# A change to a kernel

A Trainium2 kernel in raw Bass. Each change is traced through the code before it is run; then its result is given, and at the end why.

## The inputs

From the reference program:

~~~python
D_MODEL = 1024
BATCH = 1
SEQ = 256
DEPTH = 1
MOBA_HEADS = 8
MOBA_HEAD_DIM = 64
MOBA_BLOCK = 256
MOBA_TOPK = 3
MOBA_Q_CHUNK = 64
RG_WIDTH = D_MODEL
RG_BLOCKS = 16
RG_BLOCK_DIM = RG_WIDTH // RG_BLOCKS
RG_CONV = 4
RG_C = 8.0
RG_A_MIN = 0.9
RG_A_MAX = 0.999
DIFF_HEADS = 4
DIFF_HEAD_DIM = 64
DIFF_Q_BLOCK = 128
D_FF = 2816
FFN_CONV = 3
N_BRANCHES = 3
RMS_EPS = 1e-6
MOBA_WIDTH = MOBA_HEADS * MOBA_HEAD_DIM
DIFF_QK_WIDTH = DIFF_HEADS * 2 * DIFF_HEAD_DIM
DIFF_V_WIDTH = DIFF_HEADS * 2 * DIFF_HEAD_DIM
IN_WIDTHS = (MOBA_WIDTH, MOBA_WIDTH, MOBA_WIDTH, DIFF_QK_WIDTH, DIFF_QK_WIDTH, DIFF_V_WIDTH, RG_WIDTH, RG_WIDTH, N_BRANCHES * D_MODEL)
IN_COLS = sum(IN_WIDTHS)
_first_inputs = first_inputs
_narrow_inputs = first_inputs
DEPTH_2 = 2
POOL_WINDOWS = (2, 4, 8, 16)
N_POOL_GROUPS = 4
POOL_GROUP_DIM = D_MODEL // 16
POOL_WIDTH = N_POOL_GROUPS * POOL_GROUP_DIM
HEAD_DIM = 64
N_Q_HEADS = D_MODEL // 128
N_KV_HEADS = 2
GROUP = N_Q_HEADS // N_KV_HEADS
def setup_inputs(seed=0):
    out = dict(first_inputs(seed))
    for name, value in second_inputs(seed + 1).items():
        if name != "x":
            out[name + "_2"] = value
    return out
def setup_inputs(seed=0):
    import zlib
    import numpy as np
    out = dict(_drawn_inputs(seed))
    spreads = {}
    factors = {'pool_scale_2': 3.643, 'attn_sinks_2': 8.0}
    for name, (base, spread) in spreads.items():
        noise = np.random.default_rng([zlib.crc32(name.encode()), seed]).standard_normal(out[name].shape)
        drawn = base * np.exp(spread * noise) if base else spread * noise
        out[name] = jnp.asarray(drawn.astype(out[name].dtype))
    for name, factor in factors.items():
        out[name] = (out[name] * factor).astype(out[name].dtype)
    return out
~~~

## The kernel

This version passes the check below. Parts that the changes do not touch are left out, as marked.

~~~python
import math
from contextlib import ExitStack
import numpy as np
import concourse.bass as bass
from concourse import mybir
P = 128
S = 256
DM = 1024
KT = DM // P
HD = 64
FF = 2816
FT = FF // P
UPT = 2 * FT
NQT = S // P
LAYERS2 = 2
MOBA_H, DIFF_H = 8, 4
ALPHA = (2 * LAYERS2) ** 0.25
RMS_EPS, LN_EPS = 1e-6, 1e-5
LAM_INIT = 0.8 - 0.6 * math.exp(-0.3 * 0)
MASKED = -1e30
RING = 3
WIN1, MERGE1 = 64, 16
WIN2, MERGE2 = 38, 8
DOWN_PARTS = (8, 7, 7)
DOWN = KT * len(DOWN_PARTS)
# ... lines 26 to 46 left out
UNITS, START = unit_table()
# ... lines 48 to 63 left out
CONST = {"ident": 0, "swap": P, "alibi": 2 * P, "slide": 5 * P, "count": 8 * P, "freq": 8 * P + 2 * S}
NCONST = CONST["freq"] + 1
# ... lines 66 to 69 left out
    diag = np.where(k <= q, (k - q) * 8.0, MASKED)
# ... lines 71 to 75 left out
        col = CONST["count"] + (g // 2) * S
# ... lines 77 to 139 left out
SLOTS = schedule()
def build(nc, args, out):
# ... lines 142 to 144 left out
    with ctx:
        def sb(name, shape, dt=f32, stack=ctx):
            return stack.enter_context(nc.sbuf_tensor(name, shape, dt))
        def sem(name):
            return ctx.enter_context(nc.semaphore(name))
# ... lines 150 to 152 left out
        xhi = sb("xhi", [P, KT, S], r32)
# ... lines 154 to 159 left out
        const = sb("const", [P, NCONST])
        ones = sb("ones", [P, P])
        ipos = sb("ipos", [P, S], i32)
        soft = sb("soft", [P, 5, KT])
        lamdot = sb("lamdot", [P, HD])
        vec = sb("vec", [P, NCOLS])
        prob = sb("prob", [P, 4, 3 * P])
        probT = sb("probT", [P, 2, 3 * P])
# ... lines 168 to 174 stand in the diff
        with ExitStack() as two:
            u2 = sb("u2", [P, 44, S], stack=two)
        fhi = sb("fhi", [P, FT, S], r32)
        flo = sb("flo", [P, FT, S], r32)
        dev = sb("dev", [P, KT, S])
# ... lines 180 to 185 stand in the diff
        va = u1[:, 64:68, :].rearrange("p a s -> p (a s)").rearrange("p (h n) -> p h n", h=2)
        vc = u1[:, 68:72, :].rearrange("p a s -> p (a s)").rearrange("p (h n) -> p h n", h=2)
        K2, V2, Q2, XC, GB, GC, GATE2, VT2 = 0, 1, 2, 8, 10, 12, 14, 38
# ... lines 189 to 194 stand in the diff
        def cst(name, n):
            return const[:, CONST[name]:CONST[name] + n]
        ident, swap = cst("ident", P), cst("swap", P)
# ... lines 198 to 204 stand in the diff
        ones_set = sem("ones_set")
        dve_chain, act_chain, pool_chain = sem("dve_chain"), sem("act_chain"), sem("pool_chain")
        scored, logits, expd, weighted, turned, turn_read, valued, out_hi, out_read = (
            sem(n) for n in ("scored", "logits", "expd", "weighted", "turned", "turn_read", "valued", "out_hi", "out_read"))
# ... lines 209 to 218 stand in the diff
        conv_start, tap1, conv_done = sem("conv_start"), sem("tap1"), sem("conv_done")
        gelued, product, f_hi, f_lo = sem("gelued"), sem("product"), sem("f_hi"), sem("f_lo")
        branch_read, merged, m_hi, m_lo = sem("branch_read"), sem("merged"), sem("m_hi"), sem("m_lo")
        diff_sq, diff_sum, diff_root, diff_y, diff_hi, diff_lo = (
            sem(n) for n in ("diff_sq", "diff_sum", "diff_root", "diff_y", "diff_hi", "diff_lo"))
        copied = sem("copied")
        angles, sines, roped, lam_exp, prep = sem("angles"), sem("sines"), sem("roped"), sem("lam_exp"), sem("prep")
        pooled, pool_y, pool_hi, pool_lo = sem("pooled"), sem("pool_y"), sem("pool_hi"), sem("pool_lo")
        gconv, gconv_hi, gconv_lo = sem("gconv"), sem("gconv_hi"), sem("gconv_lo")
        stored = sem("stored")
        block = ctx.enter_context(nc.Block())
        def wait(eng, s, base, it=0, per=0):
            if isinstance(it, int):
                if base + it * per > 0:
                    eng.wait_ge(s, base + it * per)
            else:
                eng.wait_ge(s, it * per + base)
        def repeat(eng, name, count, per, body, peel_first=False):
            rounds = count // per
            lo, hi = (1 if peel_first else 0), rounds - 1
            n0 = START[name]
            for i in range(lo * per):
                body(n0 + i, i, 0)
            if hi > lo:
                with eng.Fori(lo, hi) as it:
                    for i in range(per):
                        body(n0 + i, i, it)
            for i in range(hi * per, count):
                body(n0 + i, i, 0)
# ... lines 248 to 265 left out
        def tile(ten, t, it=0, per=0):
            return ten[:, t:t + 1, :] if isinstance(it, int) else ten[:, bass.ds(it * per + t, 1), :]
# ... lines 268 to 270 left out
        def as_tile(ap):
            return ap.rearrange("p (o s) -> p o s", o=1)
# ... lines 273 to 305 left out
        def branch_part(base, t, branch):
            if branch == 0:
                return merged_tile(base, t)
            return tmp[:, 2 * (t % 2) + branch - 1, :]
        def merged_tile(base, t):
            return u1[:, XR + t, :] if base == 0 else u2[:, 42 + t % 2, :]
        def gate_tile(l, branch, t):
            return u1[:, GATE1 + branch * KT + t, :] if l is None else u2[:, GATE2 + branch * KT + t, :]
        NORMS = ("mix", "ffn", "final", "ln10", "ln20", "ln11", "ln21")
# ... lines 315 to 326 stand in the diff
                wait(sp, split_lo, n - RING + 1, it, per)
                tiles = per // len(DOWN_PARTS) if array.startswith("w_down") else per
                src = args[array][t:t + 1] if isinstance(it, int) else args[array][bass.ds(it * tiles + t, 1)]
                sp.dma_start(raw[:, n % RING, 0:blocks * P], src[:, :, first * P:(first + blocks) * P].rearrange(
                    "o p n -> (o p) n")).then_inc(arrived[n % RING], 16)
            def loads(name, count, per):
# ... lines 333 to 339 stand in the diff
            for n in range(RING, WIN1 + MERGE1):
                load(n)
            loads("wout1", KT, 3)
            loads("up1", UPT, 6)
            loads("down1", DOWN, 6)
            for l in range(LAYERS2):
# ... lines 346 to 351 left out
            for t in range(KT):
                sp.wait_ge(normed, XIN["ln21"] + t + 1)
                sp.dma_start(out[:, t, :], x[:, t, :]).then_inc(stored, 16)
            sp.wait_ge(stored, 16 * KT)
        @block.gpsimd
        def _(pool):
            count = [0]
            def link(ins):
                count[0] += 1
                ins.then_inc(pool_chain, 1)
                pool.wait_ge(pool_chain, count[0])
# ... lines 363 to 398 left out
            STEPS = {"scores": step_scores, "pool_sums": step_pool_sums, "rg_input": step_rg_input, "rg_scan": step_rg_scan}
# ... lines 400 to 403 left out
            def ffn(f, name):
# ... lines 405 to 408 left out
                def body(n, i, it):
# ... lines 410 to 413 left out
                    wait(pool, gelued, p + 1, it, 3)
                    wait(pool, f_lo, p - 2, it, 3)
                    pool.tensor_tensor(tile(fprod, t % 3), tile(ugate, t % 3), tile(uval, t % 3), ALU.mult).then_inc(product, 1)
# ... lines 417 to 420 left out
            def merge(base, units):
                for t in range(KT):
                    m = merged_tile(base, t)
                    for branch in (2, 1):
                        done = units * t + (1 if units == 2 and branch == 2 else units)
                        pool.wait_ge(branch_read, BRANCH_BASE[base] + done)
                        ins = pool.tensor_tensor(m, m, branch_part(base, t, branch), ALU.add)
                        if branch == 1:
# ... lines 429 to 443 stand in the diff
                if n >= len(UNITS):
                    return
                blocks = UNITS[n][3]
# ... lines 447 to 460 stand in the diff
                act.wait_ge(act_chain, sqrt_loads[0])
# ... lines 462 to 474 stand in the diff
            norm_hi("mix", dev)
            hi_part(1)
            hi_part(2)
            def step_prepare_sines():
                act.wait_ge(angles, 1)
                act.activation(rope_cs[:, 1, :], tmp[:, 0, :], ACT.Sin).then_inc(sines, 1)
                act.activation(rope_cs[:, 0, :], tmp[:, 0, :], ACT.Sin, scale=0.5).then_inc(sines, 1)
                act.wait_ge(prep, 2)
                act.activation(small[:, SP2:SP2 + KT], small[:, SP2:SP2 + KT], ACT.Exp, scale=-1.0).then_inc(lam_exp, 1)
                act.activation(small[:, LAMS + 2:LAMS + 4], small[:, LAMS:LAMS + 2], ACT.Exp).then_inc(lam_exp, 1)
            def step_turn_v(which, half):
                u = MISC[("turn_v", which, half)]
                act.wait_ge(misc_done, u + 1)
                act.activation((va, vc)[which][:, half, :], ps_misc[:], ACT.Copy).then_inc(misc_read, 1)
# ... lines 489 to 492 left out
            def step_scores(j):
# ... lines 494 to 498 left out
                if j >= 16:
                    sk = (j - 16) % 8
                    e = act.activation(small[:, SINK + 2 * s:SINK + 2 * s + 2], small[:, NEGM + 2 * s:NEGM + 2 * s + 2], ACT.Exp,
                                       bias=col(f"sinks{(j - 16) // 8}", sk))
# ... lines 503 to 575 left out
            for n in range(WIN1):
                act.wait_ge(unit_done, n + 1)
                ps = bank_of(n)[:, 0:S]
                if 24 <= n < 32:
                    t = n - 24
                    act.activation(u1[:, XR + t, :], ps, ACT.Identity, scale=col("rg_conv", 5 * t + 3),
                                   bias=col("rg_conv", 5 * t + 4)).then_inc(conv_start, 1)
                elif n < 40:
                    act.activation(u1[:, n if n < 24 else RGATE + n - 32, :], ps, ACT.Copy).then_inc(copied, 1)
                else:
                    act.activation(u1[:, GATE1 + n - 40, :], ps, ACT.Tanh, scale=0.5,
                                   bias=small[:, HBG + n - 40:HBG + n - 39]).then_inc(copied, 1)
                steps(n, WIN1 - 1)
            def merge(first, per_tile, base):
                for t in range(KT + 1):
                    if t < KT:
                        for u in range(per_tile):
                            hi_part(first + per_tile * t + u + 2)
                    t -= 1
                    if t < 0:
                        continue
# ... lines 597 to 624 stand in the diff
                    act.activation(tile(fhi, t, it, 3), tile(fprod, t % 3), ACT.Copy).then_inc(f_hi, 1)
                def body(n, i, it):
                    hi_part(n + 2, it, 6)
                    p, r = FT * f + i // 2, (i // 2) % 3
                    wait(act, unit_done, n + 1, it, 6)
                    wait(act, product, p - 2, it, 3)
                    ps, dst = bank_of(RESULT[name] + i)[:, 0:S], (ugate, uval)[i % 2][:, r, :]
                    if silu:
                        act.activation(dst, ps, ACT.Copy, scale=tap(cols, 3, 2, i, it)).then_inc(conv_start, 1)
# ... lines 634 to 636 left out
                    if i % 2:
                        wait(act, conv_done, KT + 2 * p + 1, it, 6)
                        act.activation(ugate[:, r, :], ugate[:, r, :], ACT.Silu if silu else ACT.Gelu_apprx_tanh).then_inc(gelued, 1)
                    elif i or not isinstance(it, int):
# ... lines 641 to 651 stand in the diff
                first = START[f"win2{l}"]
                hi_part(first + 2)
                for i in range(WIN2):
                    n = first + i
                    act.wait_ge(unit_done, n + 1)
                    ps = bank_of(RESULT[f"win2{l}"] + i)[:, 0:S]
                    if i < 14:
                        if i in (6, 7):
                            dst = pads[:, 0, i - 6, 16:16 + S]
                        else:
                            dst = u2[:, i, :]
                        act.activation(dst, ps, ACT.Copy).then_inc(copied, 1)
                    else:
# ... lines 665 to 680 stand in the diff
                w = slice(block * P, (block + 1) * P)
                pe.matmul(ps, whi[:, slot, w], hi, start=first, stop=False)
                pe.matmul(ps, whi[:, slot, w], lo, start=False, stop=False)
                return pe.matmul(ps, wlo[:, slot, w], hi, start=False, stop=last)
            def begin(n, result, it=0, per=0, rper=0):
                wait(pe, split_lo, n + 1, it, per)
                if result is not None and result >= 2:
                    ahead = 0 if isinstance(it, int) else rper
                    done, count = FREE[result - 2 + ahead]
                    wait(pe, done, count - ahead, it, rper)
            def plain(n, result, ps, it=0, per=0, rper=0, ready=None):
                begin(n, result, it, per, rper)
                for k in range(KT):
                    if ready is not None:
# ... lines 695 to 709 stand in the diff
                wait(pe, misc_read, u)
                for t in range(4):
                    mm = pe.transpose(ps_misc[:, t * P:(t + 1) * P], u1[:, (VA, VC)[which] + t, half * P:(half + 1) * P], ident)
                mm.then_inc(misc_done, 1)
            def step_turn_v2(l):
                u = MISC[("turn_v2", l)]
                pe.wait_ge(copied, copies_before(l) + 2)
                wait(pe, misc_read, u)
                for half in range(NQT):
                    mm = pe.transpose(ps_misc[:, half * P:(half + 1) * P], u2[:, V2, half * P:(half + 1) * P], ident)
                mm.then_inc(misc_done, 1)
# ... lines 721 to 771 left out
            def step_rg_gates(t):
# ... lines 773 to 777 left out
                for g in range(2):
                    mm = pe.matmul(ps_misc[:, g * S:(g + 1) * S], rgw[:, g * KT + t, :], u1[:, XR + t, :], start=True, stop=True,
                                   skip_group_check=True)
                mm.then_inc(misc_done, 1)
            def step_pool_mix(l):
# ... lines 783 to 785 left out
                for t in range(2):
                    mm = pe.matmul(ps_misc[:, t * S:(t + 1) * S], poolw[:, 2 * l + t, :], u2[:, 39 + t, :], start=True, stop=True,
                                   skip_group_check=True)
                mm.then_inc(misc_done, 1)
            STEPS = {"turn_v": step_turn_v, "turn_v2": step_turn_v2, "rope": step_rope, "scores": step_scores,
# ... lines 791 to 796 left out
            def merge(first, result, units, ready):
                n, r = first, result
                for t in range(KT):
                    for parts in units:
# ... lines 801 to 805 left out
                        for which, (y, blocks) in enumerate(parts):
                            ps = branch_bank(r, which, t)
                            for k in range(blocks):
                                mm = product_of(ps, n % RING, b, yhi[:, y + k, :], ylo[:, y + k, :], k == 0, k == blocks - 1)
# ... lines 810 to 828 stand in the diff
                    k0 = sum(DOWN_PARTS[:part])
                    if t == 0 and isinstance(it, int):
                        pe.wait_ge(f_lo, FT * f + k0 + DOWN_PARTS[part])
                    for k in range(DOWN_PARTS[part]):
# ... lines 833 to 849 stand in the diff
                    pe.wait_ge(load_const, 16)
# ... lines 851 to 859 stand in the diff
                    r = RESULT[name] + i
                    plain(START[name] + i, r, bank_of(r)[:, 0:S], ready=(x_lo, XPART["ln20" if l else "final"]) if i == 0 else None)
# ... lines 862 to 872 stand in the diff
            def link(ins):
                count[0] += 1
                ins.then_inc(dve_chain, 1)
                dve.wait_ge(dve_chain, count[0])
            def lo_part(n, it=0, per=0):
# ... lines 878 to 880 left out
                wait(dve, split_hi, n + 1, it, per)
                dve.tensor_tensor(wlo[:, n % RING, w], raw[:, n % RING, w], whi[:, n % RING, w].bitcast(f32), ALU.subtract) \
# ... lines 883 to 919 stand in the diff
            lo_part(2)
            neg, z, z2, poly = (soft[:, i, :] for i in range(4))
            def step_prepare_scalars():
                for at, name, n in ((HBA, "rg_b_a", KT), (HBX, "rg_b_x", KT), (HBG, "b_gate", 3 * KT)):
                    dve.tensor_scalar(small[:, at:at + n], col(name, 0, n), 0.5, None, ALU.mult)
# ... lines 925 to 929 left out
                dve.tensor_tensor(small[:, SP2:SP2 + KT], neg, col("rg_lambda", 0, KT), ALU.max).then_inc(prep, 1)
            def step_prepare_turns():
                dve.wait_ge(load_pos, 16)
                dve.wait_ge(load_const, 16)
# ... lines 934 to 1066 left out
            STEPS = {"prepare_scalars": step_prepare_scalars, "prepare_turns": step_prepare_turns,
                     "prepare_angles": step_prepare_angles, "prepare_series": step_prepare_series,
                     "prepare_sum": step_prepare_sum, "prepare_softplus": step_prepare_softplus,
                     "prepare_cosines": step_prepare_cosines, "scores": step_scores, "weights": step_weights, "values": step_values,
# ... lines 1071 to 1083 stand in the diff
                    dve.wait_ge(m_hi, base + t + 1)
                    dve.scalar_tensor_tensor(xlo[:, t, :], merged_tile(base, t), 0.5, xhi[:, t, :].bitcast(f32), ALU.mult,
                                             ALU.subtract).then_inc(m_lo, 1)
                n, r = first, result
                for t in range(KT):
                    for unit, branches in enumerate(units):
# ... lines 1090 to 1093 left out
                        if t >= 2:
                            dve.wait_ge(merged, base + t - 1)
                        for which, branch in enumerate(branches):
                            ins = dve.scalar_tensor_tensor(branch_part(base, t, branch), gate_tile(l, branch, t), 1.0,
                                                           branch_bank(r, which, t), ALU.add, ALU.mult)
                        ins.then_inc(branch_read, 1)
                        n, r = n + 1, r + 1
                split(KT - 1)
            def residual(name, t, n, alpha, bank, it=0, per=0, tiles=0):
# ... lines 1103 to 1112 stand in the diff
                    q = KT + UPT * f + i
                    dst = (ugate, uval)[i % 2][:, (i // 2) % 3, :]
                    ps = bank_of(RESULT[name] + i)
                    wait(dve, conv_start, q + 1, it, 6)
                    dve.scalar_tensor_tensor(dst[:, 1:], ps[:, 0:S - 1], tap(cols, width, 1, i, it), dst[:, 1:], ALU.mult, ALU.add) \
                        .then_inc(tap1, 1)
                    wait(dve, tap1, q - KT + 1, it, 6)
# ... lines 1120 to 1131 stand in the diff
                    ps, xr = bank_of(n), u1[:, XR + t, :]
                    dve.wait_ge(conv_start, t + 1)
                    for back in (1, 2):
                        link(dve.scalar_tensor_tensor(xr[:, back:], ps[:, 0:S - back], col("rg_conv", 5 * t + 3 - back), xr[:, back:],
                                                      ALU.mult, ALU.add))
                    dve.scalar_tensor_tensor(xr[:, 3:], ps[:, 0:S - 3], col("rg_conv", 5 * t), xr[:, 3:], ALU.mult, ALU.add) \
# ... lines 1138 to 1158 stand in the diff
    for _ in range(4):
        e = math.floor(math.log2(rest)) - 9
# ... lines 1161 to 1234 left out
    args = {n: nc.dram_tensor(f"in_{n}", a.shape, mybir.dt.from_np(a.dtype), kind="ExternalInput").ap() for n, a in arrays.items()}
# ... lines 1236 to 1239 left out
~~~

## The check

Each version is built for the chip and then run in the instruction-level simulator with its race detector on. The run must end, and the outputs must be finite and agree with the reference within bounds. A version can fail by a data race, a semaphore race, a deadlock, NaN or inf, wrong values, a read of memory that it has not written, or a refusal by the build. The simulator fills memory that was never written with NaN and refuses most reads of bytes that still belong to an earlier tile. The race detector takes semaphore waits and drains, with what follows from them, as order. Queue order serves between TensorE's matmuls and transposes, except in the row-tile case below; on another engine it does not order a compute instruction's write after an earlier compute instruction's read, whatever the distance. It also counts as data races, when nothing orders them, two engines on one PSUM bank and 32-partition quadrant, reads included; two matmuls from different row tiles of one tiling mode into one bank and quadrant; and two Pool instructions in which different Q7 cores both read or both write the same 16 partitions, the cores being counted from each operand's start partition. A wait on an engine's compute instruction covers its earlier compute instructions. Most reads of SBUF or PSUM bytes last written under another tensor's name are refused, padding included.

## Change 1, to the kernel above

~~~diff
--- before.py
+++ after.py
@@ -168,7 +168,8 @@
         table = sb("table", [P, 2, 3 * P])
         rope_cs = sb("rope_cs", [P, 2, S])
         tmp = sb("tmp", [P, 4, S])
-        root = sb("root", [P, S])
+        acc = sb("acc", [P, 2, S])
+        stats = sb("stats", [P, 10])
         small = sb("small", [P, 96])
         with ExitStack() as one:
             u1 = sb("u1", [P, 72, S], stack=one)
@@ -180,6 +181,8 @@
         ugate = sb("ugate", [P, 3, S])
         uval = sb("uval", [P, 3, S])
         fprod = sb("fprod", [P, 3, S])
+        mean_rows = fprod[:, 2, :]
+        diag = fprod[:, 0:2, :]
         pads = sb("pads", [P, 4, 2, 16 + S])
         zpad = sb("zpad", [P, 2, 2 + S])
         QA, KA, VA, QC, KC, VC, XR, RGATE, GATE1 = 0, 4, 8, 12, 16, 20, 24, 32, 40
@@ -189,6 +192,9 @@
         NEGM, ROWSUM, RECIP, SINK = 0, 8, 16, 24
         LAMS, NLAM, G08, HBA, HBX, SP2 = 32, 37, 38, 40, 48, 56
         HBG = 64
+        DEVIATION, INVERSE, NMEAN, MEAN2, VAR = 0, 2, 4, 6, 8
+        def statistic(c, n=2):
+            return stats[:, c:c + n]
         def col(name, i=0, n=1):
             a = COLS[name] + i
             return vec[:, a:a + n]
@@ -198,7 +204,11 @@
         bank = [ctx.enter_context(nc.psum_tensor(f"bank{i}", [P, 512], f32)) for i in range(8)]
         unit_bank = bank[0:3]
         ps_score, ps_turn, ps_out, ps_stat, ps_misc = bank[3:8]
-        load_x, load_vec, load_const, load_rg, load_pos = (sem(n) for n in ("load_x", "load_vec", "load_const", "load_rg", "load_pos"))
+        square_sums, dev_sums = ps_misc[:, 0:2], ps_misc[:, 2:4]
+        spread_inverse, spread_mean, shift_sum = ps_misc[:, S:2 * S], ps_stat[:, S:2 * S], ps_stat[:, 0:S]
+        load_vec, load_const, load_rg, load_pos, load_ident = (
+            sem(n) for n in ("load_vec", "load_const", "load_rg", "load_pos", "load_ident"))
+        load_x = [sem(f"load_x{i}") for i in range(KT // 2)]
         arrived = [sem(f"arrived{i}") for i in range(RING)]
         split_hi, split_lo = sem("split_hi"), sem("split_lo")
         unit_done = sem("unit_done")
@@ -209,10 +219,14 @@
         tabled = sem("tabled")
         vt_turned, vt_read = sem("vt_turned"), sem("vt_read")
         misc_done, misc_read = sem("misc_done"), sem("misc_read")
-        squared, summed, rooted, inverted = sem("squared"), sem("summed"), sem("rooted"), sem("inverted")
+        squared, dve_squared, summed, rooted, inverted, spread = (
+            sem(n) for n in ("squared", "dve_squared", "summed", "rooted", "inverted", "spread"))
         normed, x_hi, x_lo = sem("normed"), sem("x_hi"), sem("x_lo")
         res_new = sem("res_new")
-        centred, dev_squared, square_used, scaled = (sem(n) for n in ("centred", "dev_squared", "square_used", "scaled"))
+        shift_ready, centred, dev_squared, scaled = (sem(n) for n in ("shift_ready", "centred", "dev_squared", "scaled"))
+        added_q, added_d = sem("added_q"), sem("added_d")
+        dev_summed, mean_ready, mean_spread, mean_copied, var_ready, recentred, mean_squared = (
+            sem(n) for n in ("dev_summed", "mean_ready", "mean_spread", "mean_copied", "var_ready", "recentred", "mean_squared"))
         rg_tanh, rg_in, rg_root, rg_hidden, rg_hi, rg_lo, rg_gelu = (
             sem(n) for n in ("rg_tanh", "rg_in", "rg_root", "rg_hidden", "rg_hi", "rg_lo", "rg_gelu"))
         rg_recip, rg_driven, rg_state = sem("rg_recip"), sem("rg_driven"), sem("rg_state")
@@ -315,12 +329,21 @@
         XIN = {n: KT * i for i, n in enumerate(NORMS)}
         XPART = XIN
         SUM = {n: i + 1 for i, n in enumerate(NORMS)}
-        SQ = {"mix": 0, "ffn": KT, "final": 2 * KT}
+        SQ = {"mix": 0, "ffn": KT // 2, "final": KT // 2 + KT}
+        ACCQ = {n: (KT - 1) * i for i, n in enumerate(NORMS[1:])}
         LNI = {"ln10": 0, "ln20": 1, "ln11": 2, "ln21": 3}
         RES = {"ffn": 0, "final": KT, "ln10": 2 * KT, "ln20": 3 * KT, "ln11": 4 * KT, "ln21": 5 * KT}
+        def deviations_due(t):
+            return [] if t < 2 else [0, 1, 2] if t == 2 else [t]
+        def deviations_due_down(t, it):
+            if not isinstance(it, int):
+                return [t - 2]
+            return [] if t < 2 else [4, 5, 6] if t == KT - 2 else [7]
         @block.sync
         def _(sp):
-            sp.dma_start(x[:], args["x"]).then_inc(load_x, 16)
+            for i in range(KT // 2):
+                sp.dma_start(x[:, 2 * i:2 * i + 2, :], args["x"][:, 2 * i:2 * i + 2, :]).then_inc(load_x[i], 16)
+            sp.dma_start(ident, args["const"][:, 0:P]).then_inc(load_ident, 16)
             sp.dma_start(vec[:], args["vec"]).then_inc(load_vec, 16)
             def load(n, it=0, per=0):
                 array, t, first, blocks = UNITS[n]
@@ -333,7 +356,7 @@
                 repeat(sp, name, count, per, lambda n, i, it: load(n, it, per))
             for n in range(RING):
                 load(n)
-            sp.dma_start(const[:], args["const"]).then_inc(load_const, 16)
+            sp.dma_start(const[:, P:], args["const"][:, P:]).then_inc(load_const, 16)
             sp.dma_start(ipos[:], args["positions"]).then_inc(load_pos, 16)
             sp.dma_start(rgw[:], args["rg_w"]).then_inc(load_rg, 16)
             sp.dma_start(poolw[:], args["pool_w"]).then_inc(load_rg, 16)
@@ -429,15 +452,41 @@
                             ins.then_inc(merged, 1)
                         else:
                             link(ins)
+            def add_tile(which, t, sums, src, done, base):
+                if t == 0:
+                    pool.tensor_copy(acc[:, sums, :], src).then_inc(done, 1)
+                else:
+                    pool.wait_ge(done, base + t)
+                    pool.tensor_tensor(acc[:, sums, :], acc[:, sums, :], src, ALU.add).then_inc(done, 1)
+            def add_squares(which):
+                for t in range(KT - 1):
+                    pool.wait_ge(squared, SQ[which] + t + 1)
+                    add_tile(which, t, 0, dev[:, t, :], added_q, ACCQ[which])
+            def layer_norm(which):
+                i = LNI[which]
+                for t in range(KT - 1):
+                    pool.wait_ge(centred, KT * i + t + 1)
+                    add_tile(which, t, 1, dev[:, t, :], added_d, (KT - 1) * i)
+                    pool.wait_ge(dev_squared, KT * i + t + 1)
+                    add_tile(which, t, 0, tmp[:, t % 2, :], added_q, ACCQ[which])
+                pool.wait_ge(mean_copied, i + 1)
+                for t in range(1, KT):
+                    if t == KT - 1:
+                        pool.wait_ge(dev_squared, KT * (i + 1))
+                    pool.tensor_tensor(dev[:, t, :], dev[:, t, :], mean_rows, ALU.add).then_inc(recentred, 1)
             for n in range(WIN1):
                 steps(n)
             merge(0, 2)
+            add_squares("ffn")
             ffn(0, "up1")
+            add_squares("final")
             for l in range(LAYERS2):
                 for n in range(START[f"win2{l}"], START[f"merge2{l}"]):
                     steps(n)
                 merge(KT * (1 + l), 1)
+                layer_norm(f"ln1{l}")
                 ffn(1 + l, f"up2{l}")
+                layer_norm(f"ln2{l}")
         @block.scalar
         def _(act):
             def hi_part(n, it=0, per=0):
@@ -447,14 +496,16 @@
                 wait(act, arrived[n % RING], 16 * (n // RING + 1), it, 16 * per // RING)
                 wait(act, unit_done, n - RING + 1, it, per)
                 act.activation(whi[:, n % RING, 0:blocks * P], raw[:, n % RING, 0:blocks * P], ACT.Copy).then_inc(split_hi, 1)
-            def norm_squares(src, which, t):
-                act.activation(dev[:, t, :], src, ACT.Square).then_inc(squared, 1)
-            def norm_root(which, eps, second=False):
-                if second:
-                    act.wait_ge(square_used, KT * (LNI[which] + 1))
+            def norm_root(which, eps):
+                if which in LNI:
+                    act.wait_ge(mean_spread, LNI[which] + 1)
+                    act.activation(mean_rows, spread_mean, ACT.Copy).then_inc(mean_copied, 1)
+                    act.wait_ge(var_ready, LNI[which] + 1)
+                    src, scale = statistic(VAR), 1.0
                 else:
                     act.wait_ge(summed, SUM[which])
-                act.activation(root[:], (ps_misc if second else ps_stat)[:, 0:S], ACT.Sqrt, scale=1.0 / DM, bias=eps_col(eps)).then_inc(rooted, 1)
+                    src, scale = square_sums, 1.0 / DM
+                act.activation(statistic(DEVIATION), src, ACT.Sqrt, scale=scale, bias=eps_col(eps)).then_inc(rooted, 1)
             def load_sqrt():
                 act.activation(small[:, 90:91], small[:, 92:93], ACT.Sqrt).then_inc(act_chain, 1)
                 sqrt_loads[0] += 1
@@ -462,13 +513,20 @@
             sqrt_loads = [0]
             def eps_col(eps):
                 return small[:, 92:93] if eps == RMS_EPS else small[:, 93:94]
+            def norm_affine(which, last):
+                g, b = which[:3] + "_g" + which[3], which[:3] + "_b" + which[3]
+                for t in range(KT):
+                    act.wait_ge(scaled, KT * LNI[which] + t + 1)
+                    if not last:
+                        act.activation(xhi[:, t, :], dev[:, t, :], ACT.Identity, scale=col(g, t), bias=col(b, t)).then_inc(x_hi, 1)
+                    act.activation(x[:, t, :], dev[:, t, :], ACT.Identity, scale=col(g, t), bias=col(b, t)).then_inc(normed, 1)
             def norm_hi(which, src):
                 for t in range(KT):
                     act.wait_ge(normed, XIN[which] + t + 1)
                     act.activation(xhi[:, t, :], src[:, t, :], ACT.Copy).then_inc(x_hi, 1)
-            act.wait_ge(load_x, 16)
-            for t in range(KT):
-                norm_squares(x[:, t, :], "mix", t)
+            for t in range(0, KT, 2):
+                act.wait_ge(load_x[t // 2], 16)
+                act.activation(dev[:, t, :], x[:, t, :], ACT.Square).then_inc(squared, 1)
             act.wait_ge(prep, 1)
             hi_part(0)
             norm_root("mix", RMS_EPS)
@@ -597,28 +655,36 @@
                     act.wait_ge(merged, base + t + 1)
                     act.activation(xhi[:, t, :], merged_tile(base, t), ACT.Copy, scale=0.5).then_inc(m_hi, 1)
             merge(START["merge1"], 2, 0)
-            def wout(first, which, base, square):
+            def square_deviation(which, t, it=0):
+                wait(act, centred, KT * LNI[which] + t + 1, it, 2)
+                if t >= 2 or not isinstance(it, int):
+                    wait(act, added_q, ACCQ[which] + t - 1, it, 2)
+                act.activation(as_tile(tmp[:, t % 2, :]), tile(dev, t, it, 2), ACT.Square).then_inc(dev_squared, 1)
+            def wout(first, which):
                 for t in range(KT):
                     hi_part(first + t + 2)
                     if t == 0:
                         load_sqrt()
-                    if square:
-                        act.wait_ge(res_new, base + t + 1)
-                        norm_squares(x[:, t, :], which, t)
-            def down(name, which, base, square):
+                    if which in LNI:
+                        for u in deviations_due(t):
+                            square_deviation(which, u)
+                    else:
+                        act.wait_ge(res_new, RES[which] + t + 1)
+                        act.activation(dev[:, t, :], x[:, t, :], ACT.Square).then_inc(squared, 1)
+            def down(name, which):
                 def body(n, i, it):
                     hi_part(n + 2, it, 6)
-                    if square and i % 3 == 2:
-                        t = i // 3
-                        wait(act, res_new, base + t + 1, it, 2)
+                    t = i // 3
+                    if i % 3 < 2:
+                        return
+                    if which in LNI:
+                        for u in deviations_due_down(t, it):
+                            square_deviation(which, u, it)
+                    else:
+                        wait(act, res_new, RES[which] + t + 1, it, 2)
                         act.activation(tile(dev, t, it, 2), tile(x, t, it, 2), ACT.Square).then_inc(squared, 1)
                 load_sqrt()
-                repeat(act, name, DOWN, 6, body)
-            def layer_norm_squares(which):
-                for t in range(KT):
-                    act.wait_ge(centred, KT * LNI[which] + t + 1)
-                    wait(act, square_used, KT * LNI[which] + t - 3)
-                    act.activation(tmp[:, t % 4, :], dev[:, t, :], ACT.Square).then_inc(dev_squared, 1)
+                repeat(act, name, DOWN, 6, body, peel_first=True)
             def ffn(f, name, cols, silu):
                 def high(t, it=0):
                     wait(act, product, FT * f + t + 1, it, 3)
@@ -641,11 +707,11 @@
                         high(i // 2 - 1, it)
                 repeat(act, name, UPT, 6, body, peel_first=True)
                 high(FT - 1)
-            wout(START["wout1"], "ffn", RES["ffn"], True)
+            wout(START["wout1"], "ffn")
             norm_root("ffn", RMS_EPS)
             norm_hi("ffn", dev)
             ffn(0, "up1", "ffn_1", False)
-            down("down1", "final", RES["final"], True)
+            down("down1", "final")
             norm_root("final", RMS_EPS)
             norm_hi("final", x)
             for l in range(LAYERS2):
@@ -665,16 +731,13 @@
                         act.activation(u2[:, i, :], ps, ACT.Tanh, scale=0.5).then_inc(copied, 1)
                     steps(n, first + WIN2 - 1)
                 merge(START[f"merge2{l}"], 1, KT * (1 + l))
-                wout(START[f"wout2{l}"], None, 0, False)
-                layer_norm_squares(f"ln1{l}")
-                norm_root(f"ln1{l}", LN_EPS, True)
-                norm_hi(f"ln1{l}", x)
+                wout(START[f"wout2{l}"], f"ln1{l}")
+                norm_root(f"ln1{l}", LN_EPS)
+                norm_affine(f"ln1{l}", False)
                 ffn(1 + l, f"up2{l}", f"ffn_2{l}", True)
-                down(f"down2{l}", None, 0, False)
-                layer_norm_squares(f"ln2{l}")
-                norm_root(f"ln2{l}", LN_EPS, True)
-                if l < LAYERS2 - 1:
-                    norm_hi(f"ln2{l}", x)
+                down(f"down2{l}", f"ln2{l}")
+                norm_root(f"ln2{l}", LN_EPS)
+                norm_affine(f"ln2{l}", l == LAYERS2 - 1)
         @block.tensor
         def _(pe):
             def product_of(ps, slot, block, hi, lo, first, last):
@@ -695,15 +758,37 @@
                         pe.wait_ge(ready[0], ready[1] + k + 1)
                     mm = product_of(ps, n % RING, k, xhi[:, k, :], xlo[:, k, :], k == 0, k == KT - 1)
                 mm.then_inc(unit_done, 1)
-            def stat(which, square, t, it=0):
-                if square:
-                    wait(pe, squared, SQ[which] + t + 1, it, 2)
+            def token_sums(dst, sources):
+                for h in range(2):
+                    for i, (src, ready, count) in enumerate(sources):
+                        if h == 0:
+                            pe.wait_ge(ready, count)
+                        mm = pe.matmul(dst[:, h:h + 1], src[:, h * P:(h + 1) * P], ones[:, 0:1], start=(i == 0),
+                                       stop=(i == len(sources) - 1))
+                return mm
+            def spread_out(dst, i):
+                return pe.matmul(dst, ones[:], diag[:, i, :], start=True, stop=True)
+            def rms(which):
+                if which == "mix":
+                    sources = [(dev[:, t, :], (squared, dve_squared)[t % 2], t // 2 + 1) for t in range(KT)]
                 else:
-                    wait(pe, res_new, RES[which] + t + 1, it, 2)
-                mm = pe.matmul(as_tile(ps_stat[:, 0:S]), ones[:], tile(dev if square else x, t, it, 2),
-                               start=(t == 0 and isinstance(it, int)), stop=(t == KT - 1))
-                if t == KT - 1:
-                    mm.then_inc(summed, 1)
+                    sources = [(acc[:, 0, :], added_q, ACCQ[which] + KT - 1), (dev[:, KT - 1, :], squared, SQ[which] + KT)]
+                token_sums(square_sums, sources).then_inc(summed, 1)
+                pe.wait_ge(inverted, SUM[which])
+                spread_out(spread_inverse, 1).then_inc(spread, 1)
+            def layer_norm_shift(which):
+                pe.wait_ge(res_new, RES[which] + 1)
+                pe.matmul(shift_sum, ones[:], x[:, 0, :], start=True, stop=True).then_inc(shift_ready, 1)
+            def layer_norm(which):
+                i = LNI[which]
+                token_sums(dev_sums, [(acc[:, 1, :], added_d, (KT - 1) * (i + 1)), (dev[:, KT - 1, :], centred, KT * (i + 1))]) \
+                    .then_inc(dev_summed, 1)
+                token_sums(square_sums, [(acc[:, 0, :], added_q, ACCQ[which] + KT - 1), (tmp[:, 1, :], dev_squared, KT * (i + 1))]) \
+                    .then_inc(summed, 1)
+                pe.wait_ge(mean_ready, i + 1)
+                spread_out(spread_mean, 0).then_inc(mean_spread, 1)
+                pe.wait_ge(inverted, SUM[which])
+                spread_out(spread_inverse, 1).then_inc(spread, 1)
             def step_turn_v(which, half):
                 u = MISC[("turn_v", which, half)]
                 pe.wait_ge(copied, 12 * (which + 1))
@@ -810,19 +895,18 @@
                                 b += 1
                         mm.then_inc(unit_done, 1)
                         n, r = n + 1, r + 1
-            def wout(name, base, which, square):
+            def wout(name, base, which):
                 for t in range(KT):
                     r = RESULT[name] + t
                     plain(START[name] + t, r, bank_of(r)[:, 0:S], ready=(m_lo, base) if t == 0 else None)
-                    if t:
-                        stat(which, square, t - 1)
-                stat(which, square, KT - 1)
+                    if t == 1 and which in LNI:
+                        layer_norm_shift(which)
             def up(name, which):
                 def body(n, i, it):
                     r = RESULT[name] + i
                     plain(n, r, bank_of(r)[:, 0:S], it, 6, 6, ready=(x_lo, XPART[which]) if i == 0 and isinstance(it, int) else None)
                 repeat(pe, name, UPT, 6, body, peel_first=True)
-            def down(name, f, which, square):
+            def down(name, f, which):
                 def body(n, i, it):
                     t, part = i // len(DOWN_PARTS), i % len(DOWN_PARTS)
                     begin(n, RESULT[name] + t if part == 0 else None, it, 6, 2)
@@ -833,17 +917,11 @@
                         mm = product_of(down_bank(name, t)[:, 0:S], n % RING, k, fhi[:, k0 + k, :], flo[:, k0 + k, :],
                                         k0 + k == 0, k0 + k == FT - 1)
                     mm.then_inc(unit_done, 1)
-                    if part == 0 and (t or not isinstance(it, int)):
-                        stat(which, square, t - 1, it)
+                    if which in LNI and i == len(DOWN_PARTS) and isinstance(it, int) and it == 0:
+                        layer_norm_shift(which)
                 repeat(pe, name, DOWN, 6, body, peel_first=True)
-                stat(which, square, KT - 1)
-            def ln_squares(which):
-                for t in range(KT):
-                    pe.wait_ge(dev_squared, KT * LNI[which] + t + 1)
-                    pe.matmul(ps_misc[:, 0:S], ones[:], tmp[:, t % 4, :], start=(t == 0), stop=(t == KT - 1)).then_inc(square_used, 1)
             pe.wait_ge(ones_set, 1)
-            for t in range(KT):
-                stat("mix", True, t)
+            rms("mix")
             for n in range(WIN1):
                 plain(n, n, bank_of(n)[:, 0:S], ready=(x_lo, 0) if n == 0 else None)
                 if n == 12:
@@ -851,9 +929,11 @@
                 steps(n)
             merge(START["merge1"], RESULT["merge1"], [[(0, 4), (12, 4)], [(4, 8)]],
                   [(out_read, DIFF_H + MOBA_H // 2), (diff_lo, DIFF_H), (rg_lo, KT)])
-            wout("wout1", 0, "ffn", True)
+            wout("wout1", 0, "ffn")
+            rms("ffn")
             up("up1", "ffn")
-            down("down1", 0, "final", True)
+            down("down1", 0, "final")
+            rms("final")
             for l in range(LAYERS2):
                 name = f"win2{l}"
                 for i in range(WIN2):
@@ -862,11 +942,11 @@
                     steps(START[name] + i)
                 merge(START[f"merge2{l}"], RESULT[f"merge2{l}"], [[(0, 2), (2, 4), (6, 2)]],
                       [(out_read, 8 + 4 * (l + 1)), (pool_lo, l + 1), (gconv_lo, 2 * l + 2)])
-                wout(f"wout2{l}", KT * (1 + l), f"ln1{l}", False)
-                ln_squares(f"ln1{l}")
+                wout(f"wout2{l}", KT * (1 + l), f"ln1{l}")
+                layer_norm(f"ln1{l}")
                 up(f"up2{l}", f"ln1{l}")
-                down(f"down2{l}", 1 + l, f"ln2{l}", False)
-                ln_squares(f"ln2{l}")
+                down(f"down2{l}", 1 + l, f"ln2{l}")
+                layer_norm(f"ln2{l}")
         @block.vector
         def _(dve):
             count = [0]
@@ -883,37 +963,58 @@
                     .then_inc(split_lo, 1)
             def low(dst, src, hi, done):
                 dve.tensor_tensor(dst, src, hi.bitcast(f32), ALU.subtract).then_inc(done, 1)
+            def on_diagonal(i, c, done):
+                for h in range(2):
+                    ins = dve.tensor_scalar(diag[:, i, h * P:(h + 1) * P], ident, statistic(c + h, 1), None, ALU.mult)
+                ins.then_inc(done, 1)
+            def invert(which):
+                dve.wait_ge(rooted, SUM[which])
+                link(dve.reciprocal(statistic(INVERSE), statistic(DEVIATION)))
+                on_diagonal(1, INVERSE, inverted)
+                dve.wait_ge(spread, SUM[which])
             def rms(which, gain, dst):
-                dve.wait_ge(rooted, SUM[which])
-                link(dve.reciprocal(root[:], root[:]))
+                invert(which)
                 for s in range(KT + 2):
                     if s < KT:
-                        dve.scalar_tensor_tensor(dst[:, s, :], x[:, s, :], col(gain, s), root[:], ALU.mult, ALU.mult).then_inc(normed, 1)
+                        dve.scalar_tensor_tensor(dst[:, s, :], x[:, s, :], col(gain, s), spread_inverse, ALU.mult, ALU.mult).then_inc(normed, 1)
                     if s >= 2:
                         t = s - 2
                         dve.wait_ge(x_hi, XPART[which] + t + 1)
                         low(xlo[:, t, :], dst[:, t, :], xhi[:, t, :], x_lo)
-            def layer_norm(which, gain, shift, last):
+            def deviation(which, t, it=0):
+                wait(dve, shift_ready, LNI[which] + 1)
+                wait(dve, res_new, RES[which] + t + 1, it, 2)
+                dve.scalar_tensor_tensor(tile(dev, t, it, 2), as_tile(shift_sum), -1.0 / P, tile(x, t, it, 2), ALU.mult, ALU.add) \
+                    .then_inc(centred, 1)
+            def layer_norm(which, last):
+                i = LNI[which]
+                dve.wait_ge(dev_summed, i + 1)
+                link(dve.tensor_scalar(statistic(NMEAN), dev_sums, -1.0 / DM, None, ALU.mult))
+                on_diagonal(0, NMEAN, mean_ready)
+                dve.tensor_tensor(statistic(MEAN2), statistic(NMEAN), statistic(NMEAN), ALU.mult).then_inc(mean_squared, 1)
+                dve.wait_ge(mean_squared, i + 1)
                 dve.wait_ge(summed, SUM[which])
-                for t in range(KT):
-                    dve.scalar_tensor_tensor(dev[:, t, :], ps_stat[:, 0:S], -1.0 / DM, x[:, t, :], ALU.mult, ALU.add).then_inc(centred, 1)
-                dve.wait_ge(rooted, SUM[which])
-                link(dve.reciprocal(root[:], root[:]))
-                base = KT * LNI[which]
-                for s in range(KT + 3):
+                dve.scalar_tensor_tensor(statistic(VAR), square_sums, 1.0 / DM, statistic(MEAN2), ALU.mult, ALU.subtract).then_inc(var_ready, 1)
+                dve.wait_ge(mean_spread, i + 1)
+                link(dve.tensor_tensor(dev[:, 0, :], dev[:, 0, :], spread_mean, ALU.add))
+                invert(which)
+                for s in range(KT + 2):
                     if s < KT:
-                        dve.tensor_tensor(dev[:, s, :], dev[:, s, :], root[:], ALU.mult).then_inc(scaled, 1)
-                    if 1 <= s <= KT:
-                        t = s - 1
-                        dve.wait_ge(scaled, base + t + 1)
-                        dve.tensor_scalar(x[:, t, :], dev[:, t, :], col(gain, t), col(shift, t), ALU.mult, ALU.add).then_inc(normed, 1)
-                    if s >= 3 and not last:
-                        t = s - 3
+                        if s:
+                            dve.wait_ge(recentred, (KT - 1) * i + s)
+                        dve.tensor_tensor(dev[:, s, :], dev[:, s, :], spread_inverse, ALU.mult).then_inc(scaled, 1)
+                    if s >= 2 and not last:
+                        t = s - 2
                         dve.wait_ge(x_hi, XPART[which] + t + 1)
+                        dve.wait_ge(normed, XIN[which] + t + 1)
                         low(xlo[:, t, :], x[:, t, :], xhi[:, t, :], x_lo)
             dve.memset(small[:, 92:93], RMS_EPS)
             dve.memset(small[:, 93:94], LN_EPS).then_inc(prep, 1)
+            for t in range(1, KT, 2):
+                dve.wait_ge(load_x[t // 2], 16)
+                dve.tensor_tensor(dev[:, t, :], x[:, t, :], x[:, t, :], ALU.mult).then_inc(dve_squared, 1)
             dve.wait_ge(load_vec, 16)
+            dve.wait_ge(load_ident, 16)
             lo_part(0)
             rms("mix", "norm_mix_g", dev)
             lo_part(1)
@@ -1071,13 +1172,13 @@
                      "diff_stats": step_diff_stats, "diff_norm": step_diff_norm, "rg_gates": step_rg_gates, "rg_recip": step_rg_recip, "rg_scan": step_rg_scan,
                      "rg_split": step_rg_split, "rope": step_rope, "pool_mix": step_pool_mix, "gated_conv": step_gated_conv}
             def steps(n, last):
+                for name, *a in SLOTS.get(n + 1, []):
+                    if name == "weights":
+                        STEPS[name](*a)
                 if n < last:
                     lo_part(n + 3)
                 for name, *a in SLOTS.get(n, []):
                     if name in STEPS and name != "weights":
-                        STEPS[name](*a)
-                for name, *a in SLOTS.get(n + 1, []):
-                    if name == "weights":
                         STEPS[name](*a)
             def merge(l, first, result, units, base):
                 def split(t):
@@ -1103,10 +1204,13 @@
                 wait(dve, unit_done, n + 1, it, per)
                 dve.scalar_tensor_tensor(tile(x, t, it, tiles), tile(x, t, it, tiles), alpha, as_tile(bank[:, 0:S]), ALU.mult, ALU.add) \
                     .then_inc(res_new, 1)
-            def wout(name, alpha):
+            def wout(name, which, alpha):
                 for t in range(KT):
                     lo_part(START[name] + t + 2)
                     residual(name, t, START[name] + t, alpha, bank_of(RESULT[name] + t))
+                    if which in LNI:
+                        for u in deviations_due(t):
+                            deviation(which, u)
             def up(f, name, cols, width):
                 def body(n, i, it):
                     lo_part(n + 2, it, 6)
@@ -1120,12 +1224,15 @@
                     dve.scalar_tensor_tensor(dst[:, 2:], ps[:, 0:S - 2], tap(cols, width, 0, i, it), dst[:, 2:], ALU.mult, ALU.add) \
                         .then_inc(conv_done, 1)
                 repeat(dve, name, UPT, 6, body, peel_first=True)
-            def down(name, alpha):
+            def down(name, which, alpha):
                 def body(n, i, it):
                     lo_part(n + 2, it, 6)
                     if i % 3 == 2:
                         residual(name, i // 3, n, alpha, down_bank(name, i // 3), it, 6, 2)
-                repeat(dve, name, DOWN, 6, body)
+                        if which in LNI:
+                            for u in deviations_due_down(i // 3, it):
+                                deviation(which, u, it)
+                repeat(dve, name, DOWN, 6, body, peel_first=True)
             for n in range(WIN1):
                 if 24 <= n < 32:
                     t = n - 24
@@ -1138,21 +1245,21 @@
                         .then_inc(conv_done, 1)
                 steps(n, WIN1 - 1)
             merge(None, START["merge1"], RESULT["merge1"], [(0, 2), (1,)], 0)
-            wout("wout1", 1.0)
+            wout("wout1", "ffn", 1.0)
             rms("ffn", "norm_ffn_g", dev)
             up(0, "up1", "ffn_1", 4)
-            down("down1", 1.0)
+            down("down1", "final", 1.0)
             rms("final", "final_g", x)
             for l in range(LAYERS2):
                 lo_part(START[f"win2{l}"] + 2)
                 for n in range(START[f"win2{l}"], START[f"merge2{l}"]):
                     steps(n, START[f"merge2{l}"] - 1)
                 merge(l, START[f"merge2{l}"], RESULT[f"merge2{l}"], [(0, 1, 2)], KT * (1 + l))
-                wout(f"wout2{l}", ALPHA)
-                layer_norm(f"ln1{l}", f"ln1_g{l}", f"ln1_b{l}", False)
+                wout(f"wout2{l}", f"ln1{l}", ALPHA)
+                layer_norm(f"ln1{l}", False)
                 up(1 + l, f"up2{l}", f"ffn_2{l}", 3)
-                down(f"down2{l}", ALPHA)
-                layer_norm(f"ln2{l}", f"ln2_g{l}", f"ln2_b{l}", l == LAYERS2 - 1)
+                down(f"down2{l}", f"ln2{l}", ALPHA)
+                layer_norm(f"ln2{l}", l == LAYERS2 - 1)
 ROUND = 1.5 * 2.0 ** 23
 def _two_pi_parts():
     parts, rest = [], 2 * math.pi
~~~

### Trace

1. Hunks in order.
 - Allocations: `root` goes; `acc` [P,2,S] and `stats` [P,10] come; `mean_rows`, `diag` alias `fprod`.
 - `square_sums` = `ps_misc` cols 0:2, `dev_sums` = `ps_misc` cols 2:4, `spread_inverse` = `ps_misc` cols 256:512, `shift_sum` and `spread_mean` = the two halves of `ps_stat`.
 - Semaphores: `load_x` becomes four, `load_ident` is split off; `dve_squared`, `spread`, `shift_ready`, `added_q`, `added_d`, `dev_summed`, `mean_*`, `var_ready`, `recentred` are added; `square_used` goes.
 - Tables `SQ`, `ACCQ`, `deviations_due`; sync loads x in four pieces and the constants in two.
 - Pool: `add_squares`, `layer_norm`.
 - ACT: new `norm_root`, `norm_affine`, `square_deviation`, `wout`, `down`.
 - PE: `token_sums`, `spread_out`, `rms`, `layer_norm_shift`, `layer_norm` in place of `stat` and `ln_squares`.
 - DVE: `invert`, `on_diagonal`, `deviation`, new `layer_norm`; `steps` issues "weights" earlier; `down` peels the first round.

2. Space: `root` gives back 1 KiB per partition; `acc` takes 2 KiB and `stats` 40 bytes. Growth is about 1 KiB. The full total includes omitted allocations, so it cannot be formed here.

3. Loads and the first norm. ACT squares tiles 0,2,4,6 after `load_x[t // 2]` and raises `squared` to 4; DVE squares 1,3,5,7 and raises `dve_squared` to 4. PE's `rms("mix")` waits `t // 2 + 1` on the matching semaphore, 1..4. `SQ["ffn"]` = 4 and `SQ["final"]` = 12 match four plus eight. `ident` is read by `on_diagonal` after `dve.wait_ge(load_ident, 16)`; PE transposes come after `inverted`, which follows that wait.

4. Is `ps_misc` shared safely in `rms`? PE raises `summed`, ACT reads `square_sums` and raises `rooted`, DVE raises `inverted`, PE writes `spread_inverse` and raises `spread`, DVE reads it. Every handover has a wait. The next PE writer of `ps_misc` follows `plain(0)`, which waits for `x_lo` up to 8; all eight DVE reads precede the eighth `x_lo`. Closed for "mix", and likewise for "ffn" and "final", whose next units have `ready=(x_lo, ...)`.

5. Accumulation in `token_sums`: each column h runs its sources start-to-stop before the next column starts. The clear by the second start touches bits only, per the Trainium skill's PSUM page, so finished column 0 keeps its data. Values come out right.

6. `fprod` reuse. `diag` is written by DVE for "final" after `rooted`, which follows all of `down1`; PE waited there for `f_lo` through 22, so the products were consumed. The following `up2` writes `fprod` after `gelued`, which depends on units that waited `x_lo`, after `spread`. No conflict.

7. Pool counts. `ACCQ` = 0,7,14,... with seven increments per norm: `add_tile` at t=0 copies without a wait, t=1 waits base+1, t=6 waits base+6. PE waits base+7. The t=0 copy over PE's earlier read of `acc` is ordered through later normalisation waits. Sound.

8. Layer norm in `wout20`, "ln10" (i=0). DVE writes residual 0, `res_new` = 17; PE at t=1 waits RES+1 = 17 and writes `shift_sum`, `shift_ready` = 1. At t=2 DVE does deviations 0,1,2 (`centred` = 1,2,3). ACT square 2 waits `added_q` ≥ 7·1+7+1 = 15, meaning Pool has added square 0; Pool needs only `centred` 1 and `dev_squared` 1. At t=7 ACT waits for square 5 to be added, which Pool can do. No cycle.
 In `down`, iteration 0 is peeled and yields none; the middle trips give t-2 with per=2 (it=1: tiles 0 and 1); the last peeled trip gives 4,5,6 then 7. All eight are covered once.

9. End of that norm on PE:
 `token_sums(dev_sums, ...).then_inc(dev_summed, 1)`, then immediately `token_sums(square_sums, ...)`. Its waits are `added_q` ≥ 21 and `dev_squared` ≥ 8. Both targets lie in `ps_misc`, columns 2:4 and 0:2 of one bank, all 128 partitions.
 On DVE: `dve.wait_ge(dev_summed, i + 1)`, then `tensor_scalar(statistic(NMEAN), dev_sums, ...)` reads `ps_misc`.
 Does anything hold PE's square matmuls until that read ends? `added_q` comes from Pool, after `centred` and `dev_squared`; `dev_squared` comes from ACT, after `centred` and `added_q`. Both chains lead back only to DVE's deviations, before the NMEAN read. The signal after that read, `mean_ready`, is awaited by PE only after the square matmuls are issued. So PE writes and DVE reads of the same bank and quadrants are unordered. The Trainium skill's PSUM page says a collision goes by bank and quadrant, not by address, so disjoint columns do not help.

10. Next place, `spread_mean`. After `mean_spread` = 1, ACT does `act.activation(mean_rows, spread_mean, ACT.Copy)` and DVE does `dve.tensor_tensor(dev[:, 0, :], dev[:, 0, :], spread_mean, ALU.add)`. DVE waits only on `mean_spread`; `mean_copied` is awaited by Pool alone. ACT's copy precedes its wait on `var_ready` and so depends on nothing later in DVE. Two engines read `ps_stat` with no order, a second pair that the check counts even as reads.

11. Rest of the norm: Pool recentres tiles 1..7, `recentred` reaches 7 per norm, and DVE waits 7i+s. ACT `norm_affine` waits `scaled`; the low split waits both `x_hi` and `normed`. These close. In the moved "weights" loop of `steps`, the bodies are left out and nothing can be read from it.

12. Weighing: no earlier refusal, deadlock or uninitialised read shows in the printed lines through "mix", "ffn" and "final". The first fault met should be the PSUM bank conflict at "ln10": PE writing `square_sums` while DVE reads `dev_sums` in `ps_misc`, followed by the ACT and DVE reads of `spread_mean` in `ps_stat`. Neither pair has an ordering wait on any schedule, so a data race is expected.

Verdict before the run: it fails with a data race (chance of passing: 4 in 100).

### Result

The version failed with a data race.

~~~text
PsumBankConflict: PSUM bank conflict (core 0): DVE READ(bank7) and the earlier PE WRITE(bank7) both use PSUM bank 7, partitions 0-31, and nothing orders them: the earlier instruction is PE instruction #5221 and engine DVE is only synchronized with PE instructions through #5217.
Prior Instruction I-9711 :  PE Matmult out=[dt.float32@bank7_set+1:[[512, 128], [1, 1]]] in=[dt.float32@ones_set:[[128, 128], [1, 1]], dt.float32@tmp_set+384:[[1024, 128], [1, 128]]] start_tensor_calc=False stop_tensor_calc=True tile_size=(128, 128) tile_position=(0, 0)  update:S[summed]++1
Current Instruction I-14854 : DVE TensorScalarPtr wait:S[dev_summed]>=1 out=[dt.float32@stats_set+4:[[10, 128], [1, 2]]] in=[dt.float32@bank7_set+2:[[512, 128], [1, 2]], -0.0009765625] op0=AluOpType.mult reverse0=False op1=AluOpType.bypass reverse1=False apply_transpose=False is_tensor_scalar_addr=False is_scalar_tensor_tensor=False is_tensor_tensor_scan=False negate_second_output=False  update:S[dve_chain]++1
~~~

## Trying a fix

Step 9 found this: the prior PE instruction reads `tmp` and raises `summed`, hence a square matmul; DVE reads bank 7 after only `dev_summed` >= 1. DVE must await `summed` first. Step 10's unordered `spread_mean` reads need DVE to await `mean_copied`.

~~~diff
--- before.py
+++ after.py
@@ -990,11 +990,12 @@
                 i = LNI[which]
                 dve.wait_ge(dev_summed, i + 1)
+                dve.wait_ge(summed, SUM[which])
                 link(dve.tensor_scalar(statistic(NMEAN), dev_sums, -1.0 / DM, None, ALU.mult))
                 on_diagonal(0, NMEAN, mean_ready)
                 dve.tensor_tensor(statistic(MEAN2), statistic(NMEAN), statistic(NMEAN), ALU.mult).then_inc(mean_squared, 1)
                 dve.wait_ge(mean_squared, i + 1)
-                dve.wait_ge(summed, SUM[which])
                 dve.scalar_tensor_tensor(statistic(VAR), square_sums, 1.0 / DM, statistic(MEAN2), ALU.mult, ALU.subtract).then_inc(var_ready, 1)
                 dve.wait_ge(mean_spread, i + 1)
+                dve.wait_ge(mean_copied, i + 1)
                 link(dve.tensor_tensor(dev[:, 0, :], dev[:, 0, :], spread_mean, ALU.add))
                 invert(which)
~~~

PE raises `summed` without needing `mean_ready`, so the earlier wait closes no cycle, and PE's next write to bank 7 waits for `inverted`. ACT's copy needs only `mean_spread`, so DVE can await it. Counts hold: `summed` reaches 4 at "ln10" and `mean_copied` rises once per norm. No space is added. The remaining risk is a later fault in the dynamic `down` rounds or in left-out bank users. Chance of passing: 86 in 100.

The patched version passed the check.

The pass confirms that the two new orders suffice together; neither was run alone, and the patched version was not run on a chip. It cures both faults. DVE gives up computing `NMEAN` while PE sums the squares, and its first recentring no longer overlaps ACT's copy. The waits on `dev_summed` and `mean_spread` stay but are now implied by the waits after them, so they could go.

## Why change 1 failed

The deciding rule is the check's, also on the Trainium skill's PSUM page: access by two engines is guarded by bank and 32-partition quadrant, reads against reads included. Before the change, layer norms kept sums in `ps_stat` and squares in `ps_misc`, and scaled from `root` in SBUF.

A chip run could go wrong if the accesses overlap: that page measured such a write-read pairing as error 1004, with readers mostly getting wrong data, though less for smaller footprints.

The trace in hindsight. The forecast was right, and step 9 decided it. Two counts hold on recount: in step 8, 14+2-1 = 15 for ACT's third square at "ln10"; in step 9, 14+7 = 21 for PE's `added_q` wait.

Step 10's second fault was not reached by the failing run; the code supports it. The patched version orders that pair too, with DVE's wait on `mean_copied`, but no run reported it or tested its hunk alone. Step 11 left the "weights" bodies open because they are not printed.

To carry over. When small results are packed into one PSUM bank, check for each reader on another engine that every matmul into any column of that bank, in the same 32-partition quadrants, is ordered before or after the read. Here the read was made to wait for the matmuls. Two engines that read one bank and quadrant must be ordered too.
